# A change to a kernel

A Trainium2 kernel in raw Bass. Each change is traced through the code before it is run; then its result is given, and at the end why.

## The inputs

From the reference program:

~~~python
D_MODEL = 1024
BATCH = 1
SEQ = 256
DEPTH = 1
CHUNK = 64
N_MEM = 256
EPS = 1e-6
SB_HEADS = 8
SB_HEAD_DIM = 64
SB_WIDTH = SB_HEADS * SB_HEAD_DIM
SB_Q_BLOCK = 128
GDN_HEADS = 4
GDN_HEAD_DIM = 128
GDN_WIDTH = GDN_HEADS * GDN_HEAD_DIM
CONV_WIDTH = 4
X_HEADS = 4
X_HEAD_DIM = D_MODEL // X_HEADS
PEER_HEADS = 8
PEER_KEYS = 128
PEER_EXPERTS = PEER_KEYS * PEER_KEYS
PEER_TOPK = 16
PEER_QDIM = 256
PEER_TOKEN_BLOCK = 128
IN_SPLIT_SIZES = (SB_WIDTH, SB_WIDTH, SB_WIDTH, GDN_WIDTH, GDN_WIDTH, GDN_WIDTH, GDN_WIDTH,
                  GDN_HEADS, GDN_HEADS, D_MODEL, D_MODEL)
IN_COLS = 3 * SB_WIDTH + 4 * GDN_WIDTH + 2 * GDN_HEADS + 2 * D_MODEL
GLA_HEADS = 4
GLA_DK = 128
GLA_DV = 128
GLA_LOWRANK = 16
GLA_TAU = 16.0
GLA_QK = GLA_HEADS * GLA_DK
GLA_V = GLA_HEADS * GLA_DV
SGU_GROUPS = 4
SGU_GROUP_DIM = 128
SGU_BLOCK = 128
SGU_W = SGU_GROUPS * SGU_GROUP_DIM
PEER_DKEY = 256
PEER_NKEYS = 128
PEER_EXPERTS_2 = PEER_NKEYS * PEER_NKEYS
def setup_inputs(seed=0):
    out = dict(first_inputs(seed))
    for name, value in second_inputs(seed + 1).items():
        if name != "x":
            out[name + "_2"] = value
    return out
def setup_inputs(seed=0):
    import zlib
    import numpy as np
    out = dict(_drawn_inputs(seed))
    spreads = {}
    factors = {'g_cross': 3.327,
     'g_mem': 2.79,
     'gla_norm_g_2': 67.424,
     'sgu_ln_g_2': 154.462,
     'sgu_ln_b_2': 156.218,
     'sgu_b_2': 74.261,
     'g_peer': 3.065,
     'norm2_g_2': 21.175}
    for name, (base, spread) in spreads.items():
        noise = np.random.default_rng([zlib.crc32(name.encode()), seed]).standard_normal(out[name].shape)
        drawn = base * np.exp(spread * noise) if base else spread * noise
        out[name] = __import__('jax').numpy.asarray(drawn.astype(out[name].dtype))
    for name, factor in factors.items():
        out[name] = (out[name] * factor).astype(out[name].dtype)
    return out
~~~

## The kernel

This version passes the check below. Parts that the changes do not touch are left out, as marked.

~~~python
from contextlib import ExitStack
import concourse.bass as bass
from concourse import mybir
ALU = mybir.AluOpType
ACT = mybir.ActivationFunctionType
AX = mybir.AxisListType
F32 = mybir.dt.float32
F32R = mybir.dt.float32r
I32 = mybir.dt.int32
U32 = mybir.dt.uint32
P = 128
S = 256
NT = S // P
# ... lines 14 to 46 left out
        self.sem, self.base, self.n = sem, 0, 0
    def up(self, by=1):
        self.n += by
        return by
    def at(self, k):
        return self.base + k
class Core:
# ... lines 54 to 59 left out
        self.ps = ctx.enter_context(nc.psum_tensor("ps", [P, BANKS, BANK], F32))
# ... lines 61 to 119 left out
    def high(self, act, upto):
        while self.high_parts < upto:
# ... lines 122 to 129 left out
            self.nc.scalar.activation(self.part(self.w_hi, m, b), self.raw_part(m, b),
                                      ACT.Copy).then_inc(self.named("weights_high").sem, 1)
# ... lines 132 to 135 left out
            v.wait_ge(self.named("weights_high").sem, self.low_parts + 1)
# ... lines 137 to 142 left out
class Filler:
    def __init__(self, K, src, units, dsts):
        self.K, self.src, self.units, self.dsts = K, src, units, dsts
# ... lines 146 to 150 left out
    def matmuls(self, pe, chunks):
        K = self.K
        ps, mm = K.ps, K.nc.tensor.matmul
        done = K.named("projected")
        for _n in range(min(chunks, CHUNKS * len(self.units) - self.chunk)):
            u, part = divmod(self.chunk, CHUNKS)
            m, (c, quarter) = self.units[u], divmod(part, CHUNKS // 2)
            hi, lo = K.split_weights(m)
# ... lines 159 to 162 left out
            for i in (2 * quarter, 2 * quarter + 1):
                for p, (w, x) in enumerate(((hi, self.src[0]), (hi, self.src[1]), (lo, self.src[0]))):
# ... lines 165 to 169 left out
    def evacuate(self, act, op=ACT.Copy):
# ... lines 171 to 175 left out
def stage_setup(K, A):
    nc = K.nc
    ps = K.ps
# ... lines 179 to 182 left out
    with nc.Block() as block:
# ... lines 184 to 201 left out
        def _(pool):
# ... lines 203 to 211 left out
            fill(K.ident[:, :], 0.0)
            keep(K.ident[:, :], [[-1, P]], 0, 1, ALU.not_equal, 1.0)
# ... lines 214 to 243 left out
        def _(pe):
            pe.wait_ge(const.sem, const.at(1))
            pe.wait_ge(params_in.sem, 16 * 7)
            nc.tensor.transpose(ps[:, 0, 0:K.NPROW], K.prow[0:K.NPROW, :], K.ident[0:K.NPROW, 0:K.NPROW])
            for n in range(4):
                last = nc.tensor.transpose(ps[:, 1, n * P:(n + 1) * P], K.sgu_raw[:, n, :], K.ident[:, :])
            last.then_inc(params_ps.sem, params_ps.up())
        @block.vector
        def _(v):
# ... lines 253 to 256 left out
            for b in range(2):
                r = slice(b * CH, (b + 1) * CH)
                for dst, src in ((K.id64, K.ident), (K.up64, K.upper), (K.low64, K.lower)):
# ... lines 260 to 270 left out
def stage_norm(K, items, sp_extra=None):
    nc = K.nc
    ps = K.ps
    sq_act, sq_vec, std, inv = K.named("mean_square_act"), K.named("mean_square_vec"), K.named("std"), K.named("inv_std")
    normed, t_ps = K.named("normed"), K.named("transposed_psum")
    t_act, t_vec = K.named("transposed_act"), K.named("transposed_vec")
    x_in = K.named("x_in")
    N = len(items)
    jobs = [(n, t, half) for n, it in enumerate(items) if it[2] is not None for t in range(NT) for half in range(2)]
    with ExitStack() as ctx, nc.Block() as block:
# ... lines 281 to 294 left out
        def _(act):
# ... lines 296 to 303 left out
            for j, (n, t, half) in enumerate(jobs):
                act.wait_ge(t_ps.sem, t_ps.at(j + 1))
                nc.scalar.activation(items[n][2][0][:, half * 4:half * 4 + 4, t * P:(t + 1) * P],
                                     ps[:, j, :].rearrange("p (k t) -> p k t", k=4),
                                     ACT.Copy).then_inc(t_act.sem, t_act.up())
        @block.vector
        def _(v):
# ... lines 311 to 326 left out
            for j, (n, t, half) in enumerate(jobs):
                v.wait_ge(t_act.sem, t_act.at(j + 1))
                hi, lo = (x[:, half * 4:half * 4 + 4, t * P:(t + 1) * P] for x in items[n][2])
                nc.vector.tensor_tensor(lo, ps[:, j, :].rearrange("p (k t) -> p k t", k=4), hi.bitcast(F32),
                                        ALU.subtract).then_inc(t_vec.sem, t_vec.up())
        @block.tensor
        def _(pe):
            for j, (n, t, half) in enumerate(jobs):
                pe.wait_ge(normed.sem, normed.at(NT * n + t + 1))
                for k in range(4):
                    last = nc.tensor.transpose(ps[:, j, k * P:(k + 1) * P],
                                               items[n][1][:, t, (half * 4 + k) * P:(half * 4 + k + 1) * P], K.ident[:, :])
# ... lines 339 to 341 left out
def cols_jobs(K, units, src, dst, op, engine, arg=None, scale=1.0):
# ... lines 343 to 354 left out
def rows_jobs(K, units, src, dst, op, engine, scale=1.0):
# ... lines 356 to 361 left out
def stage_project(K, jobs, splits=(), split_waits={}, conv=None, norm_next=False, sigmoid=None):
    nc = K.nc
    ps = K.ps
# ... lines 365 to 382 left out
        K.used_at[job[1]] = done.n + j + 1
    prefetch = min(last_unit + 2, len(K.units))
    with nc.Block() as block:
# ... lines 386 to 394 left out
        def _(pe):
            for j, (kind, n, src, off, m, k, dst, op, e, arg, scale) in enumerate(jobs):
                kt = K.units[n][1]
                hi, lo = K.split_weights(n)
# ... lines 399 to 401 left out
                for c in range(k):
                    for i in range(kt):
# ... lines 404 to 407 left out
                        for p, (w, x) in enumerate(((hi, x_hi), (hi, x_lo), (lo, x_hi))):
# ... lines 409 to 417 left out
        def _(act):
            def operand(upto):
                for s in range(s_hi.n - s_hi.base, len(splits)):
# ... lines 421 to 425 left out
                    nc.scalar.activation(x_hi[:, :, :], src[:, :, :], ACT.Copy).then_inc(s_hi.sem, s_hi.up())
# ... lines 427 to 491 left out
def stage_stick_breaking(K, qT, kT, v_rows, o_pair, fill):
    nc = K.nc
    ps = K.ps
# ... lines 495 to 500 left out
    with ExitStack() as ctx, nc.Block() as block:
# ... lines 502 to 571 left out
        def _(act):
# ... lines 573 to 593 left out
            for g in range(NG):
                act.wait_ge(o_ps.sem, o_ps.at(g + 1))
                ac.activation(o_pair[0][:, 2 * g:2 * g + 2, :], ps[:, 2 * g:2 * g + 2, 0:S], ACT.Copy).then_inc(o_out.sem, o_out.up())
# ... lines 597 to 625 left out
def stage_delta_rule(K, cv, gzT, ba, o_pair, fill, gate, x_rows):
    nc = K.nc
    ps = K.ps
    sg = K.named
    NB = NT * GH
    with ExitStack() as ctx, nc.Block() as block:
# ... lines 632 to 635 left out
        def half(b):
            return slice(b * CH, (b + 1) * CH)
        sq = K.XN.rearrange("p t (h s) -> p (t h) s", s=S)
        osq = K.XN.rearrange("p t (h s) -> p t h s", h=GH)[:, :, :, 0:P]
        kr, vr = sb("kr", [P, NT, GH, P]), sb("vr", [P, NT, GH, P])
        last = fill.units[-1]
# ... lines 642 to 708 left out
        def _(v):
# ... lines 710 to 781 left out
            for n in range(NCH - 1):
                T, b = divmod(n, 2)
                if n:
                    v.wait_ge(ws_ps.sem, ws_ps.at(n))
                    v.wait_ge(sol_out.sem, sol_out.at(T + 1))
                    ve.tensor_tensor(u_[half(b), T, :, :], u_[half(b), T, :, :], bank4(2)[half(b)],
# ... lines 788 to 803 left out
            ve.tensor_tensor(u_[half(1), NT - 1, :, :], u_[half(1), NT - 1, :, :], bank4(2)[half(1)],
# ... lines 805 to 819 left out
        def _(act):
# ... lines 821 to 829 left out
            for T in range(NT):
                act.wait_ge(rows_ps.sem, rows_ps.at(T + 1))
                ac.activation(vr[:, T, :, :], bank4(4 + T), ACT.Copy).then_inc(rows_out.sem, rows_out.up())
# ... lines 833 to 850 left out
            for T in range(NT):
                act.wait_ge(kt_ps.sem, kt_ps.at(T + 1))
                ac.activation(kr[:, T, :, :], bank4(4 + T), ACT.Copy).then_inc(kt_out.sem, kt_out.up())
# ... lines 854 to 858 left out
            for n in range(1, len(LEVELS)):
                for T in range(NT):
# ... lines 861 to 865 left out
                    ac.activation(ZT[:, T, :, :], half4(3 * T), ACT.Copy).then_inc(z_out.sem, z_out.up())
            for T in range(NT):
                act.wait_ge(sol_ps.sem, sol_ps.at(T + 1))
                ac.activation(u_[:, T, :, :], bank4(3 * T), ACT.Copy).then_inc(sol_out.sem, sol_out.up())
            act.wait_ge(w_ps.sem, w_ps.at(1))
            for b in (1, 0):
                ac.activation(wT[:, b, :, :, :], ps[:, 1 + 3 * b, :].rearrange("p (t h c) -> p t h c", t=NT, h=GH),
                              ACT.Copy).then_inc(w_out.sem, w_out.up())
            fill.evacuate(act)
            K.high(act, PARTS * (fill.units[6] + 1))
            for n in range(NCH):
                T, b = divmod(n, 2)
                act.wait_ge(o_ps.sem, o_ps.at(n + 1))
                ac.activation(oT[:, :, n * CH:(n + 1) * CH], half4(3 * (n % 2)), ACT.Copy).then_inc(o_out.sem, o_out.up())
# ... lines 880 to 893 left out
            for T in range(NT):
                tt = slice(T * P, (T + 1) * P)
                act.wait_ge(o_gated.sem, o_gated.at(T + 1))
                ac.activation(o_pair[0][:, :, tt], oT[:, :, tt], ACT.Copy).then_inc(o_high.sem, o_high.up())
# ... lines 898 to 901 left out
        def _(pe):
            mm = nc.tensor.matmul
            tr = nc.tensor.transpose
            for T in range(NT):
                for h in range(GH):
                    last = tr(ps[:, 4 + T, h * P:(h + 1) * P], v_[:, h, T * P:(T + 1) * P], K.ident[:, :])
# ... lines 908 to 926 left out
            for T in range(NT):
                for h in range(GH):
                    for b in range(2):
                        c = (T * GH + h) * CH
                        last = mm(ps[half(b), 0, c:c + CH], gb[half(b), T, h, 0:CH], K.up64[half(b), :], start=True, stop=True)
            last.then_inc(gc_ps.sem, gc_ps.up())
            fill.matmuls(pe, 6)
            for n, (ready, done) in enumerate(((k_n, gram_k), (q_n, gram_q))):
                pe.wait_ge(ready.sem, ready.at(1))
                rhs_ = (k_, q_)[n]
                for T in range(NT):
                    for h in range(GH):
                        for b in range(2):
                            c, s = (T * GH + h) * CH, slice(T * P + b * CH, T * P + (b + 1) * CH)
                            last = mm(ps[half(b), 2 + n, c:c + CH], k_[:, h, s], rhs_[:, h, s], start=True, stop=True)
                last.then_inc(done.sem, done.up())
            for T in range(NT):
                for h in range(GH):
                    last = tr(ps[:, 4 + T, h * P:(h + 1) * P], k_[:, h, T * P:(T + 1) * P], K.ident[:, :])
# ... lines 946 to 949 left out
            for T in range(NT):
                for h in range(GH):
                    for b in range(2):
                        c = (T * GH + h) * CH
                        last = mm(ps[:, b, c:c + CH], gb[half(b), T, h, :], K.up64[half(b), :], start=True, stop=True)
            last.then_inc(gc_all.sem, gc_all.up())
            for T in range(NT):
# ... lines 957 to 960 left out
                for h in range(GH):
                    for b in range(2):
                        last = mm(ps[half(b), 3 * T + 2, h * CH:(h + 1) * CH], Q_[half(b), 0, T, h, :], K.id64[half(b), :],
# ... lines 964 to 968 left out
            for n in range(1, len(LEVELS)):
                for T in range(NT):
# ... lines 971 to 975 left out
                    for h in range(GH):
                        for b in range(2):
                            last = mm(ps[half(b), 3 * T, h * CH:(h + 1) * CH], Q_[half(b), n, T, h, :], XT[half(b), T, h, :],
# ... lines 979 to 981 left out
                for T in range(NT):
# ... lines 983 to 985 left out
                    for h in range(GH):
                        for b in range(2):
                            last = mm(ps[half(b), 3 * T + 2, h * CH:(h + 1) * CH], X_[half(b), T, h, :], ZT[half(b), T, h, :],
                                      start=True, stop=True)
                    last.then_inc(xT_ps.sem, xT_ps.up())
                    if n < len(LEVELS) - 1:
                        if T == 0 and n == 1:
                            pe.wait_ge(kt_out.sem, kt_out.at(NT))
                        for h in range(GH):
                            for b in range(2):
                                last = mm(ps[half(b), 3 * T + 1, h * CH:(h + 1) * CH], ZT[half(b), T, h, :], X_[half(b), T, h, :],
# ... lines 997 to 1002 left out
            for T in range(NT):
                pe.wait_ge(xT_out.sem, xT_out.at(NT * (len(LEVELS) - 1) + T + 1))
                for h in range(GH):
                    for b in range(2):
                        last = mm(ps[half(b), 3 * T, h * P:(h + 1) * P], XT[half(b), T, h, :], vb[half(b), T, h, :],
                                  start=True, stop=True)
                last.then_inc(sol_ps.sem, sol_ps.up())
            for T in range(NT):
                for h in range(GH):
                    for b in range(2):
                        c = (T * GH + h) * CH
                        last = mm(ps[:, 1 + 3 * b, c:c + CH], kbe[half(b), T, h, :], XT[half(b), T, h, :], start=True, stop=True)
            last.then_inc(w_ps.sem, w_ps.up())
            for n in range(NCH):
                T, b = divmod(n, 2)
                pe.wait_ge(sol_out.sem, sol_out.at(T + 1))
                if n:
# ... lines 1020 to 1024 left out
                    for h in range(GH):
                        last = mm(ps[half(b), 2, h * P:(h + 1) * P], wT[:, b, T, h, :], states[:, (n - 1) % 2, h, :],
# ... lines 1027 to 1030 left out
                if n < NCH - 1:
                    for h in range(GH):
                        last = mm(ps[:, 5, h * P:(h + 1) * P], kd[half(b), T, h, :], u_[half(b), T, h, :], start=True, stop=True)
# ... lines 1034 to 1041 left out
                for h in range(GH):
# ... lines 1043 to 1045 left out
                    last = mm(o, u_[half(b), T, h, :], e_up[half(b), T, h, :], start=n == 0, stop=True)
# ... lines 1047 to 1057 left out
def stage_cross_attention(K, qT, kT, v_rows, o_pair):
    nc = K.nc
    ps = K.ps
# ... lines 1061 to 1065 left out
    with ExitStack() as ctx, nc.Block() as block:
# ... lines 1067 to 1071 left out
        def _(pe):
# ... lines 1073 to 1079 left out
            for T in range(NT):
                pe.wait_ge(w_rdy.sem, w_rdy.at(T + 1))
                for m in range(NM // P):
                    for h in range(XH):
                        last = nc.tensor.transpose(ps[:, 4 + 2 * T + m, h * P:(h + 1) * P], pr[:, T, h, m * P:(m + 1) * P],
                                                   K.ident[:, :])
# ... lines 1086 to 1117 left out
        def _(act):
# ... lines 1119 to 1124 left out
            for c in range(KD // 2):
                act.wait_ge(o_ps.sem, o_ps.at(c + 1))
                nc.scalar.activation(o_pair[0][:, 2 * c:2 * c + 2, :], ps[:, c, :].rearrange("p (c s) -> p c s", s=S),
                                     ACT.Copy).then_inc(o_out.sem, o_out.up())
    K.end_stage()
def stage_gla_sgu(K, qT, kr, vr, rT, alT, suT, sv, ya_pair, yb_pair):
    nc = K.nc
    ps = K.ps
# ... lines 1133 to 1138 left out
    with ExitStack() as ctx, nc.Block() as block:
# ... lines 1140 to 1143 left out
        St = sb("S", [P, NCH, GH, P])
# ... lines 1145 to 1147 left out
        yaT, ybT = (K.XN[:, n, :].rearrange("p (h s) -> p h s", h=GH) for n in range(2))
# ... lines 1149 to 1243 left out
        def _(act):
# ... lines 1245 to 1262 left out
            ac.activation(yaT[:, :, :], o, ACT.Copy).then_inc(o_out.sem, o_out.up())
# ... lines 1264 to 1269 left out
            for n, (y, pair) in enumerate(((ybT, yb_pair), (yaT, ya_pair))):
                act.wait_ge(y_made.sem, y_made.at(1 + n))
                ac.activation(pair[0], y[:, :, :], ACT.Copy).then_inc(y_high.sem, y_high.up())
    K.end_stage()
def stage_peer(K, units, wq, sk, nkeys, sk_dma, table_u, table_v, gelu):
    nc = K.nc
    ps = K.ps
# ... lines 1277 to 1281 left out
    nb = -(-nkeys // 4)
    sq_act, sq_vec, std, inv, normed, t_ps, t_act, t_vec = (sg(n) for n in (
        "mean_square_act", "mean_square_vec", "std", "inv_std", "normed", "transposed_psum", "transposed_act", "transposed_vec"))
    sk_ps, sk_out, q_out, s_ps, s_out = (sg("key_" + n) for n in ("psum", "T", "query", "scores", "scores_out"))
# ... lines 1286 to 1288 left out
        K.used_at[m] = done.n + p + 1
# ... lines 1290 to 1297 left out
    with ExitStack() as ctx, nc.Block() as block:
# ... lines 1299 to 1312 left out
        K.raw_query = sb("raw_query", [P, UNIT])
        ub = K.wring.rearrange("p a b -> p (a b)").rearrange("p (r d) -> p r d", d=D)
        vbuf = sb("v", [P, RING, D])
        uj = (sb("uj", [P, D])[:, :], K.XN[:, 0, :])
# ... lines 1317 to 1342 left out
        def _(v):
# ... lines 1344 to 1356 left out
                    after(1)
                    ve.max_index(ti[:, 0, 0:8], tv[:, 0, 0:8], hs[:, 0, :]).then_inc(tk.sem, 1)
                    ve.match_replace(hs2[:, 0, :], tv[:, 0, 0:8], hs[:, 0, :], NEG).then_inc(tk.sem, 1)
                elif part == 1:
                    after(2)
                    ve.max_index(ti[:, 1, 0:8], tv[:, 1, 0:8], hs[:, 1, :]).then_inc(tk.sem, 1)
                    ve.match_replace(hs2[:, 1, :], tv[:, 1, 0:8], hs[:, 1, :], NEG).then_inc(tk.sem, 1)
                    after(4)
                    ve.max(tv[:, 0, 8:16], hs2[:, 0, :]).then_inc(tk.sem, 1)
                    after(6)
                    ve.max(tv[:, 1, 8:16], hs2[:, 1, :]).then_inc(tk.sem, 1)
                elif part == 2:
                    after(7)
                    ve.max_index(ti[:, 0, 8:16], tv[:, 0, 8:16], hs2[:, 0, :]).then_inc(tk.sem, 1)
                    after(8)
                    ve.max_index(ti[:, 1, 8:16], tv[:, 1, 8:16], hs2[:, 1, :]).then_inc(tk.sem, 1)
                    ve.tensor_tensor(cand[:, :, :], tv[:, 0, :].unsqueeze(2).to_broadcast([P, TOPK, TOPK]),
                                     tv[:, 1, :].unsqueeze(1).to_broadcast([P, TOPK, TOPK]), ALU.add).then_inc(tk.sem, 1)
                elif part == 3:
                    after(11)
                    ve.max(bv[:, 0:8], c1).then_inc(tk.sem, 1)
                    ve.tensor_copy(tf[:, :, :], ti[:, :, :]).then_inc(tk.sem, 1)
                    after(12)
                    ve.max_index(bp[:, 0:8], bv[:, 0:8], c1).then_inc(tk.sem, 1)
                    ve.match_replace(c2, bv[:, 0:8], c1, NEG).then_inc(tk.sem, 1)
                elif part == 4:
                    after(15)
                    ve.max(bv[:, 8:16], c2).then_inc(tk.sem, 1)
                    after(16)
                    ve.max_index(bp[:, 8:16], bv[:, 8:16], c2).then_inc(tk.sem, 1)
                    if g >= SHIFTS:
                        v.wait_ge(g_exp.sem, g_exp.at(g - SHIFTS + 1))
                    ve.tensor_scalar(shifted[:, g % SHIFTS, :], bv[:, :], bv[:, 0:1], None, ALU.subtract).then_inc(tk.sem, 1)
                elif part == 5:
                    after(17)
                    ve.tensor_scalar(pp[:, 0, :], bp[:, :], 4, None, ALU.logical_shift_right).then_inc(tk.sem, 1)
                    ve.tensor_scalar(pp[:, 1, :], bp[:, :], TOPK - 1, None, ALU.bitwise_and).then_inc(tk.sem, 1)
                    after(20)
                    ve.tensor_copy(pf[:, :, :], pp[:, :, :]).then_inc(tk.sem, 1)
                elif part == 6:
                    after(21)
                    for a in range(2):
                        ve.tensor_tensor(eq[:, a, :, :], pf[:, a, :].unsqueeze(2).to_broadcast([P, TOPK, TOPK]),
                                         K.iota16[:, :].unsqueeze(1).to_broadcast([P, TOPK, TOPK]), ALU.is_equal).then_inc(tk.sem, 1)
                    for a in range(2):
                        after(22 + a)
                        ve.tensor_tensor(eq[:, a, :, :], eq[:, a, :, :], tf[:, a, :].unsqueeze(1).to_broadcast([P, TOPK, TOPK]),
                                         ALU.mult).then_inc(tk.sem, 1)
                else:
                    after(25)
                    ve.tensor_reduce(sel[:, :, :], eq[:, :, :, :], AX.X, ALU.add).then_inc(tk.sem, 1)
                    after(26)
                    ve.scalar_tensor_tensor(out=sel[:, 0, :], in0=sel[:, 0, :], scalar=float(NK), in1=sel[:, 1, :],
                                            op0=ALU.mult, op1=ALU.add).then_inc(tk.sem, 1)
                    after(27)
                    ve.tensor_copy(idx[:, T, h * TOPK:(h + 1) * TOPK], sel[:, 0, :]).then_inc(picked.sem, 1)
            def weigh(g):
                v.wait_ge(g_exp.sem, g_exp.at(g + 1))
                ve.reciprocal(ginv[:, g % 2:g % 2 + 1], gsum[:, g % 2:g % 2 + 1]).then_inc(g_inv.sem, 1)
                if g >= 2:
                    v.wait_ge(dia.sem, dia.at(TOPK * (g - 1)))
                v.wait_ge(g_inv.sem, g_inv.at(g + 1))
                v.wait_ge(act_r.sem, act_r.at(g + 1))
                ve.scalar_tensor_tensor(out=weight[:, g % 2, :], in0=active[:, g % 2, :], scalar=ginv[:, g % 2:g % 2 + 1],
                                        in1=gate[:, g % 2, :], op0=ALU.mult, op1=ALU.mult).then_inc(wts.sem, 1)
            def add_tokens(T):
                v.wait_ge(pe_used.sem, pe_used.at(on_tensor(PER_T * (T + 1))))
                ve.tensor_tensor(K.X[:, T, :], K.X[:, T, :], ps[:, 2 * T:2 * T + 2, :].rearrange("p b c -> p (b c)"),
                                 ALU.add).then_inc(out_r.sem, 1)
            for T in range(1, NT):
                ve.scalar_tensor_tensor(out=K.XN[:, T, :], in0=K.X[:, T, :], scalar=1.0 / D, in1=K.X[:, T, :], op0=ALU.mult,
                                        op1=ALU.mult, accum_out=ss[:, T:T + 1]).then_inc(sq_vec.sem, sq_vec.up())
            v.wait_ge(std.sem, std.at(1))
            ve.reciprocal(iv[:, :], sd[:, :]).then_inc(inv.sem, inv.up())
            v.wait_ge(sg(f"gain_in{gain_slot}").sem, 16 * gain_load)
            v.wait_ge(inv.sem, inv.at(1))
            for T in range(NT):
                ve.scalar_tensor_tensor(out=K.XN[:, T, :], in0=K.X[:, T, :], scalar=iv[:, T:T + 1], in1=K.gain[:, gain_slot, :],
                                        op0=ALU.mult, op1=ALU.mult).then_inc(normed.sem, normed.up())
            for j in range(2 * NT):
# ... lines 1437 to 1443 stand in the diff
                top_k(0, part)
            for g in range(HEADS):
                for s in range(TOPK):
                    i = g * TOPK + s
                    v.wait_ge(u_in[i % RING].sem, u_in[i % RING].at(16 * (i // RING + 1)))
                    if i >= 2:
                        v.wait_ge(u_used.sem, u_used.at(i - 1))
                    if i % PER_T == 0:
                        v.wait_ge(x_ps.sem, x_ps.at(g // PH + 1))
                    ve.scalar_tensor_tensor(out=uj[i % 2], in0=ub[:, i % RING, :], scalar=1.0, in1=tokens(g // PH),
                                            op0=ALU.mult, op1=ALU.mult, accum_out=hidden[:, g % 2, s:s + 1]).then_inc(u_used.sem, 1)
                    if s == 0:
                        if g:
                            weigh(g - 1)
                    elif g == 0:
                        if s <= TK_PARTS:
                            top_k(1, s - 1)
                        if s >= TK_PARTS:
                            top_k(2, s - TK_PARTS)
                    elif g + 2 < HEADS and 1 <= s <= TK_PARTS:
                        top_k(g + 2, s - 1)
                    elif g == PH + 2 and s == TOPK - 2:
                        add_tokens(0)
                    if i in LOW_AT:
                        K.low(v, PARTS * (n0 + 3 + LOW_AT.index(i)))
            weigh(HEADS - 1)
            v.wait_ge(wts.sem, wts.at(HEADS))
            for n, s in enumerate(LAST_VEC):
                j = FIRST_LAST + s
                v_arrived(v, j)
                if n:
                    v.wait_ge(vec_used.sem, vec_used.at(n))
                ve.scalar_tensor_tensor(out=K.X[:, NT - 1, :], in0=vbuf[:, j % RING, :], scalar=weight[:, (HEADS - 1) % 2, s:s + 1],
                                        in1=K.X[:, NT - 1, :], op0=ALU.mult, op1=ALU.add).then_inc(vec_used.sem, 1)
            v.wait_ge(vec_used.sem, vec_used.at(len(LAST_VEC)))
            add_tokens(NT - 1)
        @block.scalar
        def _(act):
            def high(p):
                K.high(act, PARTS * (n0 + p + 1))
            def query(p):
                act.wait_ge(done.sem, done.at(p + 1))
                if p >= 2:
                    act.wait_ge(s_ps.sem, s_ps.at(p - 1))
                nc.scalar.activation(qT[:, p % 2, :, :], ps[:, 6 + p % 2, :].rearrange("p (c t) -> p c t", c=2),
                                     ACT.Copy).then_inc(q_out.sem, 1)
            def scored(p):
                act.wait_ge(s_ps.sem, s_ps.at(p + 1))
                nc.scalar.activation(scores[:, :, 2 * p * NK:2 * (p + 1) * NK], ps[:, 2 + p % 2, :].rearrange("p (t c) -> p t c", t=NT),
                                     ACT.Copy).then_inc(s_out.sem, 1)
            def gate_exp(g):
                act.wait_ge(tk.sem, tk.at(TK_STEPS * g + TK_SHIFTED))
                nc.scalar.activation(gate[:, g % 2, :], shifted[:, g % SHIFTS, :], ACT.Exp,
                                     accum_out=gsum[:, g % 2:g % 2 + 1]).then_inc(g_exp.sem, 1)
                nc.scalar.activation(K.unread[:, :], K.ones[:, 0:1], gelu).then_inc(ready.sem, 1)
            def tokens_out(T):
                nc.scalar.activation(tokens(T), K.XN[:, T, :], ACT.Copy).then_inc(x_ps.sem, 1)
            nc.scalar.activation(K.XN[:, 0, :], K.X[:, 0, :], ACT.Square, scale=float(D) ** -0.5,
                                 accum_out=ss[:, 0:1]).then_inc(sq_act.sem, sq_act.up())
            act.wait_ge(sq_act.sem, sq_act.at(1))
            act.wait_ge(sq_vec.sem, sq_vec.at(NT - 1))
            nc.scalar.activation(sd[:, :], ss[:, :], ACT.Sqrt, bias=K.eps[:, 0:1]).then_inc(std.sem, std.up())
            high(0)
            for j in range(2 * NT):
# ... lines 1508 to 1521 stand in the diff
            high(2)
            query(1)
            scored(1)
            gate_exp(0)
            high(3)
            query(2)
            scored(2)
            high(4)
            query(3)
            scored(3)
            high(5)
            query(4)
            scored(4)
            for g in range(HEADS):
                act.wait_ge(u_used.sem, u_used.at(TOPK * (g + 1)))
                nc.scalar.activation(active[:, g % 2, :], hidden[:, g % 2, :], gelu).then_inc(act_r.sem, 1)
                act.wait_ge(wts.sem, wts.at(g + 1))
                for s in range(TOPK):
                    j = g * TOPK + s
                    if on_vector(j):
                        continue
                    n = on_tensor(j)
                    if n >= DIAGS:
                        act.wait_ge(pe_used.sem, pe_used.at(n - DIAGS + 1))
                    nc.scalar.activation(diag[:, n % DIAGS, :], K.ident[:, :], ACT.Copy,
                                         scale=weight[:, g % 2, s:s + 1]).then_inc(dia.sem, 1)
                if g + 1 < HEADS:
                    gate_exp(g + 1)
                if 5 + g < PH:
                    if 6 + g < PH:
                        high(6 + g)
                    query(5 + g)
                    scored(5 + g)
                elif 5 + g == PH:
                    act.wait_ge(q_out.sem, q_out.at(PH))
                    tokens_out(1)
            K.sqrt_table()
        @block.gpsimd
        def _(pool):
            def gather_u(i):
                g, s = divmod(i, TOPK)
                if s == 0:
                    pool.wait_ge(picked.sem, picked.at(g + 1))
                if i == 0:
                    pool.wait_ge(p_lo.sem, PARTS * (n0 + 2))
                if i >= RING:
                    pool.wait_ge(u_used.sem, u_used.at(i - RING + 1))
                nc.gpsimd.indirect_dma_start(ub[:, i % RING, :], None, table_u, bass.IndirectOffsetOnAxis(
                    ap=idx[:, g // PH, i % PER_T:i % PER_T + 1], axis=0)).then_inc(u_in[i % RING].sem, 16)
            def gather_v(j):
                if j >= RING:
                    if on_vector(j - RING):
                        pool.wait_ge(vec_used.sem, vec_used.at(LAST_VEC.index(j - RING - FIRST_LAST) + 1))
                    else:
                        pool.wait_ge(pe_used.sem, pe_used.at(on_tensor(j - RING) + 1))
                nc.gpsimd.indirect_dma_start(vbuf[:, j % RING, :], None, table_v, bass.IndirectOffsetOnAxis(
                    ap=idx[:, j // PER_T, j % PER_T:j % PER_T + 1], axis=0)).then_inc(v_in[j % RING].sem, 16)
            for i in range(RING):
                gather_u(i)
            for j in range(RING):
                gather_v(j)
            for i in range(RING, RING + LAG):
                gather_u(i)
            for i in range(RING + LAG, ROWS):
                gather_u(i)
                gather_v(i - LAG)
            for j in range(ROWS - LAG, ROWS):
                gather_v(j)
        @block.tensor
        def _(pe):
            mm = nc.tensor.matmul
            def query(p):
                hi, lo = K.split_weights(n0 + p)
                pe.wait_ge(p_hi.sem, PARTS * (n0 + p + 1))
                if p >= 2:
                    pe.wait_ge(q_out.sem, q_out.at(p - 1))
                for c in range(2):
                    for i in range(KD):
                        for m, x in enumerate(K.XNT):
                            mm(ps[:, 6 + p % 2, c * S:(c + 1) * S], hi[:, i, c * P:(c + 1) * P], x[:, i, :],
                               start=c == 0 and i == 0 and m == 0, stop=False, skip_group_check=True)
                pe.wait_ge(p_lo.sem, PARTS * (n0 + p + 1))
                for c in range(2):
                    for i in range(KD):
                        last = mm(ps[:, 6 + p % 2, c * S:(c + 1) * S], lo[:, i, c * P:(c + 1) * P], K.XNT[0][:, i, :],
                                  start=False, stop=i == KD - 1, skip_group_check=True)
                last.then_inc(done.sem, 1)
            def score(p):
                pe.wait_ge(q_out.sem, q_out.at(p + 1))
                if p >= 2:
                    pe.wait_ge(s_out.sem, s_out.at(p - 1))
                for T in range(NT):
                    for c in range(2):
                        at = (T * 2 + c) * NK
                        last = mm(ps[:, 2 + p % 2, at:at + NK], qT[:, p % 2, c, T * P:(T + 1) * P], sk[:, (2 * p + c) % nkeys, :],
                                  start=True, stop=True)
# ... lines 1618 to 1636 stand in the diff
                if 5 + g < PH and s == TOPK // 2:
                    query(5 + g)
                if 5 + g < PH and s == TOPK // 2 + 2:
                    score(5 + g)
                if on_vector(j):
                    continue
                T, n = j // PER_T, on_tensor(j)
                pe.wait_ge(dia.sem, dia.at(n + 1))
                v_arrived(pe, j)
                if j == PER_T:
                    pe.wait_ge(s_out.sem, s_out.at(PH))
                ends = j == PER_T - 1 or n == ROWS - len(LAST_VEC) - 1
                for c in range(2):
                    last = mm(ps[:, 2 * T + c, :], diag[:, n % DIAGS, :], vbuf[:, j % RING, c * BANK:(c + 1) * BANK],
                              start=j % PER_T == 0, stop=ends)
                last.then_inc(pe_used.sem, 1)
        for sig, by in ((tk, TK_STEPS * HEADS), (picked, HEADS), (u_used, ROWS), (pe_used, ROWS - len(LAST_VEC)),
                        (vec_used, len(LAST_VEC)), (dia, ROWS - len(LAST_VEC)), (out_r, NT), (x_ps, NT), (g_exp, HEADS), (g_inv, HEADS),
                        (act_r, HEADS), (wts, HEADS), (ready, HEADS), (p_in, 16 * (PH - 2)),
                        (done, PH), (q_out, PH), (s_ps, PH), (s_out, PH)):
            sig.up(by)
        for sig in u_in + v_in:
            sig.up(16 * ROWS // RING)
    K.gains_used += 1
    K.end_stage()
def stage_store(K, out):
    nc = K.nc
    stored = K.named("stored")
    with nc.Block() as block:
        @block.sync
        def _(sp):
            sp.dma_start(out.rearrange("(t p) d -> p t d", p=P), K.XN[:, :, :]).then_inc(stored.sem, stored.up(16))
            sp.wait_ge(stored.sem, stored.at(16))
    K.end_stage()
def program(nc, A, out):
    with ExitStack() as root:
        K = Core(nc, root)
        sb = K.sb
        K.X = sb("X", [P, NT, D])
        K.XN = sb("XN", [P, NT, D])
        K.XNT = (sb("XNT_high", [P, KD, S], F32R), sb("XNT_low", [P, KD, S], F32R))
        K.wring = sb("wring", [P, RAW, UNIT])
        K.w_hi, K.w_lo = sb("w_hi", [P, SPLIT, UNIT], F32R), sb("w_lo", [P, SPLIT, UNIT], F32R)
        K.gain = sb("gain", [P, GAIN_SLOTS, D])
        K.ident, K.ones, K.neg_ones, K.neg_tri, K.upper, K.lower, K.same = (
            sb(name, [P, P]) for name in ("ident", "ones", "neg_ones", "neg_tri", "upper", "lower", "same"))
        K.in_chunk = sb("in_chunk", [P, 2, P])
        K.id64, K.up64, K.low64 = (sb(name, [P, CH]) for name in ("id64", "up64", "low64"))
        K.level64 = sb("level64", [P, len(LEVELS), CH])
        K.eps, K.unread = sb("eps", [P, 1]), sb("unread", [P, 1])
        K.iota16i, K.iota16 = sb("iota16i", [P, TOPK], I32), sb("iota16", [P, TOPK])
        K.NPROW = TAPS * 3 * GH + 1 + GH
        K.prow, K.pcol = sb("prow", [64, P]), sb("pcol", [P, 64])
        K.gdn_gain = K.pcol[:, TAPS * 3 * GH:TAPS * 3 * GH + 1]
        K.gla_gain = K.pcol[:, TAPS * 3 * GH + 1:K.NPROW]
        K.wgu = sb("wgu", [LOWRANK, GW])
        K.a_log, K.a_exp, K.dt_bias = sb("a_log", [P, GH]), sb("a_exp", [P, GH]), sb("dt_bias", [P, GH])
        K.sgu_wT = sb("sgu_wT", [P, GH, P])
        K.gains = [A[n] for n in ("g_mix", "g_cross", "g_mem", "g_peer", "g_final", "norm1_g", "norm2_g", "final_g")]
        W1, W2 = A["w_in"], A["w_in_2"]
        gates1 = 3 * SB_W + 4 * GW + 2 * GH
        gates2 = 4 * GW + LOWRANK + 2 * GW
        add = K.add_units
        u_conv, u_sb, u_gz, u_ba = add(W1, 3 * SB_W, 3 * GW), add(W1, 0, 3 * SB_W), add(W1, 3 * SB_W + 3 * GW, GW), add(W1, 3 * SB_W + 4 * GW, 2 * GH)
        u_gate1 = add(W1, gates1, 2 * D)
        u_up1 = add(A["w_sb_up"], 0, D, BANK), add(A["w_gdn_up"], 0, D, BANK)
        u_mix = add(A["w_mix_out"], 0, D)
        u_cq, u_ckv, u_co = add(A["w_cq"], 0, D), add(A["w_ckv"], 0, 2 * D), add(A["w_co"], 0, D)
        u_pq1 = add(A["w_pq"], 0, 2 * D, ring=2)
        u_q2, u_k2, u_v2, u_r2 = (add(W2, n * GW, GW) for n in range(4))
        u_al, u_su, u_sv = add(W2, 4 * GW, P, P), add(W2, 4 * GW + LOWRANK, GW), add(W2, 5 * GW + LOWRANK, GW)
        u_gate2 = add(W2, gates2, 2 * D)
        u_up2 = add(A["w_branch_a"], 0, D, BANK), add(A["w_branch_b"], 0, D, BANK)
        u_out2 = add(A["w_out"], 0, D)
        u_pq2 = add(A["peer_wq"], 0, 2 * D, ring=2)
        K.query_ends = [u_pq1[2], u_pq2[2]]
        K.load_limit = K.next_limit(0)
        with ExitStack() as c:
            K.sgu_raw = sb("sgu_raw", [P, GH, P], ctx=c)
            K.level = sb("level", [P, len(LEVELS), P], ctx=c)
            stage_setup(K, A)
        stage_norm(K, [(K.X, K.XN, K.XNT)])
# ... lines 1719 to 1730 left out
        with ExitStack() as c:
# ... lines 1732 to 1734 left out
            with ExitStack() as c2:
# ... lines 1736 to 1738 left out
                with ExitStack() as c3:
                    sq_, sk_ = (K.XN[:, T, :].rearrange("p (c s) -> p c s", s=S) for T in range(NT))
                    sv_ = sb("sb_v", [P, 4, S], ctx=c3)
                    sv_r = sv_[:, :, :].rearrange("p a b -> p (a b)").rearrange("p (t n) -> p t n", t=NT)
                    with ExitStack() as c4:
# ... lines 1744 to 1746 left out
                        jobs += cols_jobs(K, u_sb[0:2], K.XNT, sq_, ACT.Copy, "A", scale=float(SB_DIM) ** -0.5)
                        jobs += cols_jobs(K, u_sb[2:4], K.XNT, sk_, ACT.Copy, "A")
                        jobs += rows_jobs(K, u_sb[4:6], K.XNT, sv_r, ACT.Copy, "A")
# ... lines 1750 to 1757 left out
        with ExitStack() as c:
# ... lines 1759 to 1761 left out
            with ExitStack() as c2:
# ... lines 1763 to 1769 left out
                with ExitStack() as c3:
                    memT = split_pair("memT", KD, c3)
                    with ExitStack() as c4:
                        mem = sb("mem", [P, NT, D], ctx=c4)
                        stage_norm(K, [(K.X, K.XN, K.XNT), (mem, memN, memT)], loads)
                    jobs = cols_jobs(K, u_cq, K.XNT, qT, ACT.Copy, "A")
                    jobs += cols_jobs(K, u_ckv[0:4], memT, kT, ACT.Copy, "A")
# ... lines 1777 to 1782 left out
            stage_norm(K, [(K.X, K.XN, None)])
            K.X, K.XN = K.XN, K.X
            first_keys.close()
            with ExitStack() as c2:
# ... lines 1787 to 1791 left out
                stage_norm(K, [(K.X, K.XN, K.XNT)], second_rows)
# ... lines 1793 to 1811 left out
        stage_norm(K, [(K.X, K.XN, None)])
# ... lines 1813 to 1840 left out
~~~

## The check

Each version is built for the chip and then run in the instruction-level simulator with its race detector on. The run must end, and the outputs must be finite and agree with the reference within bounds. A version can fail by a data race, a semaphore race, a deadlock, NaN or inf, wrong values, a read of memory that it has not written, or a refusal by the build. The simulator fills memory that was never written with NaN and refuses most reads of bytes that still belong to an earlier tile.

## Change 1, to the kernel above

~~~diff
--- before.py
+++ after.py
@@ -1437,7 +1437,7 @@
                 T, half = divmod(j, 2)
                 v.wait_ge(t_act.sem, t_act.at(j + 1))
                 hi, lo = (x[:, half * 4:half * 4 + 4, T * P:(T + 1) * P] for x in K.XNT)
-                ve.tensor_tensor(lo, ps[:, j, :].rearrange("p (k t) -> p k t", k=4), hi.bitcast(F32),
+                ve.tensor_tensor(lo, ps[:, 2 * NT + j, :].rearrange("p (k t) -> p k t", k=4), hi.bitcast(F32),
                                  ALU.subtract).then_inc(t_vec.sem, t_vec.up())
             K.low(v, PARTS * (n0 + 2))
             for part in range(TK_PARTS):
@@ -1508,14 +1508,14 @@
                 T, half = divmod(j, 2)
                 act.wait_ge(t_ps.sem, t_ps.at(j + 1))
                 nc.scalar.activation(K.XNT[0][:, half * 4:half * 4 + 4, T * P:(T + 1) * P],
-                                     ps[:, j, :].rearrange("p (k t) -> p k t", k=4), ACT.Copy).then_inc(t_act.sem, t_act.up())
+                                     ps[:, 2 * NT + j, :].rearrange("p (k t) -> p k t", k=4), ACT.Copy).then_inc(t_act.sem, t_act.up())
             high(1)
             for b in range(nb):
                 k = min(4, nkeys - 4 * b)
                 act.wait_ge(sk_ps.sem, sk_ps.at(1))
-                nc.scalar.activation(sk[:, 4 * b:4 * b + k, :], ps[:, 4 + b, 0:k * P].rearrange("p (k n) -> p k n", k=k),
+                nc.scalar.activation(sk[:, 4 * b:4 * b + k, :], ps[:, b, 0:k * P].rearrange("p (k n) -> p k n", k=k),
                                      ACT.Copy).then_inc(sk_out.sem, sk_out.up())
-            act.wait_ge(sk_out.sem, sk_out.at(nb))
+            act.wait_ge(t_vec.sem, t_vec.at(2 * NT))
             tokens_out(0)
             query(0)
             scored(0)
@@ -1618,19 +1618,20 @@
                 last.then_inc(s_ps.sem, 1)
             pe.wait_ge(sk_dma.sem, sk_dma.at(0))
             for n in range(nkeys):
-                last = nc.tensor.transpose(ps[:, 4 + n // 4, (n % 4) * P:(n % 4 + 1) * P], sk[:, n, :], K.ident[:, :])
+                last = nc.tensor.transpose(ps[:, n // 4, (n % 4) * P:(n % 4 + 1) * P], sk[:, n, :], K.ident[:, :])
             last.then_inc(sk_ps.sem, sk_ps.up())
             for j in range(2 * NT):
                 T, half = divmod(j, 2)
                 pe.wait_ge(normed.sem, normed.at(T + 1))
                 for k in range(4):
-                    last = nc.tensor.transpose(ps[:, j, k * P:(k + 1) * P], K.XN[:, T, (half * 4 + k) * P:(half * 4 + k + 1) * P],
+                    last = nc.tensor.transpose(ps[:, 2 * NT + j, k * P:(k + 1) * P], K.XN[:, T, (half * 4 + k) * P:(half * 4 + k + 1) * P],
                                                K.ident[:, :])
                 last.then_inc(t_ps.sem, t_ps.up())
             pe.wait_ge(t_vec.sem, t_vec.at(2 * NT))
-            pe.wait_ge(sk_out.sem, sk_out.at(nb))
             for p in range(5):
                 query(p)
+                if p == 0:
+                    pe.wait_ge(sk_out.sem, sk_out.at(nb))
                 score(p)
             for j in range(ROWS):
                 g, s = divmod(j, TOPK)
~~~

### Trace

1. The diff, hunk by hunk.
 - Vector residual loop: the PSUM operand moves from `ps[:, j, :]` to `ps[:, 2 * NT + j, :]`.
 - ScalarE token loop: the same move of the read bank.
 - ScalarE key loop: the read moves from bank `4 + b` to bank `b`.
 - ScalarE wait before `tokens_out(0)`: `sk_out` at `nb` becomes `t_vec` at `2 * NT`.
 - TensorE key transposes: the destination moves from bank `4 + n // 4` to `n // 4`.
 - TensorE token transposes: the destination moves from bank `j` to `2 * NT + j`.
 - TensorE wait on `sk_out`: it moves from before the query loop to between `query(0)` and `score(0)`.

2. Bank numbers. With `S = 256`, `NT = 2`, so `j` runs over 0 to 3 and `2 * NT + j` over 4 to 7. The old key banks `4 + n // 4` had to stay within eight banks, so `n // 4` is at most 3. Keys now use at most banks 0 to 3 and tokens banks 4 to 7. Every index is in range, and each 512-column destination is one whole bank.

3. Do producer and readers agree on the new banks? Token `j = 0`: TensorE writes bank 4 and increments `t_ps` after four transposes; ScalarE waits `t_ps.at(1)` and reads bank 4; Vector waits `t_act.at(1)` and reads bank 4. `j = 2`: bank 6, with counts 3 and 3. `j = 3`: bank 7, with counts 4 and 4. Keys: `n = 0..3` fill bank 0, read by `b = 0` through `ps[:, b, 0:k * P]` with `k = min(4, nkeys - 4 * b)`; later groups follow the same mapping. A short last group reads only the columns written, so no bank is read before it is filled.

4. Could a bank collision occur while the three engines overlap? ScalarE on bank 5 may run beside Vector on bank 4 and TensorE on bank 6, all different. Vector enters bank `4 + j` only after the ScalarE copy of that bank has completed, through `t_act`. ScalarE reads key banks 0 to 3 after the token copies, while Vector may still be on banks 4 to 7. The PSUM page of the Trainium skill makes a collision a matter of two engines in one bank and quadrant; the two groups are disjoint here.

5. May `query(0)` write bank 6 before the keys have been evacuated? It follows `pe.wait_ge(t_vec.sem, t_vec.at(2 * NT))`, so Vector has finished banks 4 to 7, and each Vector read came after the matching ScalarE read. The unfinished key copies read banks 0 to 3 and write `sk`; `query(0)` reads `hi`, `lo` and `K.XNT` and writes bank 6. Nothing is shared. Bank 6 carries old bits from the `j = 2` transposes, but the first query matmul has `start` true and clears the whole bank's bits, so the `c = 1` columns overwrite first and then add.

6. Does `score(0)` find finished keys and a free bank? It writes bank `2 + 0 % 2 = 2` and reads `sk`. The moved wait `sk_out.at(nb)` stands immediately before it and covers every key copy, both the `sk` writes and the reads of banks 0 to 3. `score(1)` in bank 3 comes later on the same queue. The output matmuls start in banks 0 and 1 for `T = 0`, also after that wait. For `T = 1` they use banks 2 and 3 after `s_out.at(PH)`. This closes the key side.

7. What did the old ScalarE wait protect, and does `t_vec` replace it? `tokens_out(0)` writes `tokens(0)`, whose definition is left out. Its semaphore is named `x_ps`, and the old wait held it until the key banks 4 to 7 were drained. `tokens_out(1)` waits for `q_out.at(PH)`, which drains the query banks 6 and 7. Output uses 0 to 3, so the printed use fits `tokens(0)` in banks 4 and 5 and `tokens(1)` in 6 and 7. Under that placement, the new hazards are the reads of banks 4 and 5 by Vector and by ScalarE's own token copies; `t_vec.at(4)` means all four Vector reads are complete, and each followed its ScalarE copy through `t_act`. TensorE's transposes there precede `t_act` and therefore `t_vec`. `query(0)` then runs in bank 6 beside ScalarE in 4 and 5, with no shared bank.

8. Does dropping `sk_out` from ScalarE expose anything else? The following ScalarE work touches `tokens(0)`, `qT` and `scores`, with reads of bank 6 and bank 2. The bank 2 read in `scored(0)` waits `s_ps.at(1)`, behind TensorE's `sk_out` wait. No later printed ScalarE line touches `sk`. The in-place key copy still starts after `sk_ps.at(1)`, when every transpose has read `sk`.

9. Could the new waits form a cycle? TensorE does the keys, then the tokens behind `normed`. ScalarE runs `high(0)`, the four token copies, `high(1)`, the key copies, and then waits `t_vec.at(4)`. Vector reaches count 4 needing only `t_act.at(4)`, which ScalarE supplied earlier, and it does so before `K.low`. TensorE's `query(0)` needs the weight parts: `high(0)` is earlier on ScalarE and each low part on Vector waits for its own high part, so those of `query(0)` do not need `high(1)`. `query(0)` no longer needs `sk_out`, and `sk_out` depends only on `sk_ps` and on the ScalarE work ahead of the key copies. ScalarE's `query(0)` waits for `done`, which needs none of its own later work. No loop exists.

10. Semaphores: `t_vec` is incremented only by Vector, four times, and both waiters ask for the final count, so its meaning is unambiguous. `sk_out` keeps its `nb` increments and TensorE still waits for all of them.

11. Stage entry: key transposes now write banks 0 to 3 after `sk_dma` without a `normed` wait. The earlier stage's code ends in its own `Block` and `K.end_stage()`; those bodies are left out. The keys formerly went into banks 4 to 7 at the same point, and earlier project and norm stages use PSUM broadly, so the printed lines show no user of low banks surviving the boundary. Operands are the same fp32 PSUM reads by ScalarE and Vector and fp32 transposes, legal as to engine.

12. Forecast: the two bank groups are exchanged consistently across all writers and readers. The riskiest access is `tokens_out(0)` overwriting banks 4 and 5, closed by `act.wait_ge(t_vec.sem, t_vec.at(2 * NT))`. Next is `score(0)` in bank 2, closed by the moved `sk_out` wait. The unseen placement of `tokens` leaves a small remainder; a pass is expected.

Verdict before the run: it passes the check (chance of passing: 94 in 100).

### Result

The version passed the check. It also gave the right result on a Trainium2 chip.

## Why change 1 passed

A near version failed with a data race:

~~~text
PsumBankConflict: PSUM bank conflict (core 0): PE WRITE(ps) and the earlier Activation READ(ps) both use PSUM bank 6, partitions 0-31, and nothing orders them: the earlier instruction is Activation instruction #232 and engine PE is only synchronized with Activation instructions through #227.
Prior Instruction I-6399 : ACT Activation wait:S[key_psum]>=1 out=[dt.float32@sk1_set+1024:[[2048, 128], [1, 512]]] in=[dt.float32@ps_set+3072:[[4096, 128], [1, 512]], 0, 1, 0] func=ActivationFunctionType.Copy  update:S[key_T]++1
[cut]
~~~

From that version to this one (the hunks that bear on the fault; 2 others are left out):

~~~diff
--- before.py
+++ after.py
@@ -1509,12 +1509,12 @@
                 act.wait_ge(t_ps.sem, t_ps.at(j + 1))
                 nc.scalar.activation(K.XNT[0][:, half * 4:half * 4 + 4, T * P:(T + 1) * P],
-                                     ps[:, j, :].rearrange("p (k t) -> p k t", k=4), ACT.Copy).then_inc(t_act.sem, t_act.up())
+                                     ps[:, 2 * NT + j, :].rearrange("p (k t) -> p k t", k=4), ACT.Copy).then_inc(t_act.sem, t_act.up())
             high(1)
             for b in range(nb):
                 k = min(4, nkeys - 4 * b)
                 act.wait_ge(sk_ps.sem, sk_ps.at(1))
-                nc.scalar.activation(sk[:, 4 * b:4 * b + k, :], ps[:, 4 + b, 0:k * P].rearrange("p (k n) -> p k n", k=k),
+                nc.scalar.activation(sk[:, 4 * b:4 * b + k, :], ps[:, b, 0:k * P].rearrange("p (k n) -> p k n", k=k),
                                      ACT.Copy).then_inc(sk_out.sem, sk_out.up())
-            act.wait_ge(sk_out.sem, sk_out.at(nb))
+            act.wait_ge(t_vec.sem, t_vec.at(2 * NT))
             tokens_out(0)
             query(0)
@@ -1619,5 +1619,5 @@
             pe.wait_ge(sk_dma.sem, sk_dma.at(0))
             for n in range(nkeys):
-                last = nc.tensor.transpose(ps[:, 4 + n // 4, (n % 4) * P:(n % 4 + 1) * P], sk[:, n, :], K.ident[:, :])
+                last = nc.tensor.transpose(ps[:, n // 4, (n % 4) * P:(n % 4 + 1) * P], sk[:, n, :], K.ident[:, :])
             last.then_inc(sk_ps.sem, sk_ps.up())
             for j in range(2 * NT):
~~~

The easiest place to break is `query(0)` on TensorE, which now runs before `pe.wait_ge(sk_out.sem, sk_out.at(nb))` and writes `ps[:, 6 + p % 2, ...]`, that is bank 6.

The near version still reads the keys from `ps[:, 4 + b, ...]`; its TensorE wait is not printed, but "nothing orders them" implies that it already has that late wait. Its message names the ScalarE copy from `ps_set+3072`; 3072 / 512 is bank 6, and `sk1_set+1024` is key 8, so it is the `b = 2` copy. A TensorE write of bank 6 is unordered against that read. The message does not name the write's line; likely it is `query(0)`.

The rule is in the message and in the Trainium skill's PSUM page: two engines on one bank and quadrant must be ordered.

Here the keys use `ps[:, b, ...]`, banks 0 to 3, so the pending copies cannot meet bank 6. `score(0)` writes bank 2 only after the `sk_out` wait. The tokens took banks 4 to 7, and TensorE's `t_vec.at(2 * NT)` wait finishes them before `query(0)`. In the original kernel the `sk_out` wait before the query loop gave this protection.

The trace in hindsight. The forecast was right. Step 5 decided it: bank 6 holds tokens, not keys, and `t_vec` at 4 closes it, while `sk_out` covers the pending key copies before `score(0)` in step 6. Step 7 guessed that `tokens(0)` lies in banks 4 and 5, since its definition is left out, and step 11 leaned on the left-out stage boundary. The pass settles that these raised no race in the simulator, and the chip run gave the right result.

To carry over. When a wait is moved later past a matmul that writes a PSUM bank, list the reads that wait used to finish and check that none still uses that bank. When banks are exchanged at the same time, check every other writer of the new banks too.
